# A change to a kernel

A Trainium2 kernel in Tile for eight cores. Each change is traced through the code before it is run; then its result is given, and at the end why.

## The inputs

From the reference program:

~~~python
D_MODEL = 2048
BATCH = 1
SEQ = 256
DEPTH = 2
CHUNK = 64
QB = 128
HEAD_DIM = 64
A_HEADS = 16
A_KV_HEADS = 4
WINDOW = 128
WINDOW_CHUNKS = WINDOW // CHUNK
B_HEADS = 16
KV_RANK = 256
IDX_HEADS = 8
IDX_DIM = 64
TOPK_MAX = 256
C_HEADS = 16
C_HEAD_DIM = 128
NUM_BUCKETS = 32
MAX_DISTANCE = 128
D_FF = 5632
CONV_W = 3
EPS = 1e-6
N_EVEN = (DEPTH + 1) // 2
N_ODD = DEPTH // 2
EVEN_SPLITS = (A_HEADS * HEAD_DIM, A_KV_HEADS * HEAD_DIM, A_KV_HEADS * HEAD_DIM,
               B_HEADS * HEAD_DIM, KV_RANK, IDX_HEADS * IDX_DIM, IDX_DIM, IDX_HEADS)
EVEN_IN = sum(EVEN_SPLITS)
MIX_WIDTH_EVEN = (A_HEADS + B_HEADS) * HEAD_DIM
MIX_WIDTH_ODD = C_HEADS * C_HEAD_DIM
kernel_name = 'hybrid_chunk_causal_swa_dsa_stickbreak_convffn'
_drawn_inputs = setup_float32
def setup_float32(seed: int = 0) -> dict:
    key = jax.random.key(0)
    ks = jax.random.split(key, 21)
    D = D_MODEL
    def nrm(k, shape, scale):
        return jax.random.normal(k, shape, jnp.float32) * scale
    return {
        'x': nrm(ks[0], (BATCH, SEQ, D), 1.0),
        'c': nrm(ks[1], (BATCH, D), 1.0),
        'rel_bias': nrm(ks[2], (NUM_BUCKETS, A_HEADS + B_HEADS), 0.5),
        'ada_w': nrm(ks[3], (DEPTH, D, 6 * D), D ** -0.5),
        'ada_b': nrm(ks[4], (DEPTH, 6 * D), 0.02),
        'norm_mix_g': 1.0 + nrm(ks[5], (DEPTH, D), 0.02),
        'norm_ffn_g': 1.0 + nrm(ks[6], (DEPTH, D), 0.02),
        'ev_w_in': nrm(ks[7], (N_EVEN, D, EVEN_IN), D ** -0.5),
        'ev_kv_norm_g': 1.0 + nrm(ks[8], (N_EVEN, KV_RANK), 0.02),
        'ev_w_uk': nrm(ks[9], (N_EVEN, B_HEADS, HEAD_DIM, KV_RANK), KV_RANK ** -0.5),
        'ev_w_uv': nrm(ks[10], (N_EVEN, B_HEADS, KV_RANK, HEAD_DIM), KV_RANK ** -0.5),
        'ev_sinks': nrm(ks[11], (N_EVEN, A_HEADS), 0.5),
        'ev_w_out': nrm(ks[12], (N_EVEN, MIX_WIDTH_EVEN, D), MIX_WIDTH_EVEN ** -0.5),
        'od_w_in': nrm(ks[13], (N_ODD, D, 3 * MIX_WIDTH_ODD), D ** -0.5),
        'od_w_out': nrm(ks[14], (N_ODD, MIX_WIDTH_ODD, D), MIX_WIDTH_ODD ** -0.5),
        'ffn_w_up': nrm(ks[15], (DEPTH, D, 2 * D_FF), D ** -0.5),
        'ffn_conv_w': nrm(ks[16], (DEPTH, CONV_W, 2 * D_FF), CONV_W ** -0.5),
        'ffn_conv_b': nrm(ks[17], (DEPTH, 2 * D_FF), 0.02),
        'ffn_w_down': nrm(ks[18], (DEPTH, D_FF, D), D_FF ** -0.5),
        'final_g': 1.0 + nrm(ks[19], (D,), 0.02),
    }
def setup_float32(seed=0):
    import zlib
    import numpy as np
    out = dict(_drawn_inputs(seed))
    spreads = {}
    factors = {'norm_mix_g': 3.079,
     'norm_ffn_g': 3.011,
     'ev_kv_norm_g': 8.0,
     'ev_sinks': 64.0,
     'ffn_conv_b': 3.607,
     'final_g': 8.296}
    for name, (base, spread) in spreads.items():
        noise = np.random.default_rng([zlib.crc32(name.encode()), seed]).standard_normal(out[name].shape)
        drawn = base * np.exp(spread * noise) if base else spread * noise
        out[name] = __import__('jax').numpy.asarray(drawn.astype(out[name].dtype))
    for name, factor in factors.items():
        out[name] = (out[name] * factor).astype(out[name].dtype)
    return out
def setup_inputs():
    return {k: jnp.asarray(v).astype(jnp.bfloat16) for k, v in setup_float32(0).items()}
~~~

## The kernel

This version passes the check below.

~~~python
import numpy as np
import ml_dtypes
from concourse import mybir, masks
import concourse.bass as bass
BF, F32, F16 = mybir.dt.bfloat16, mybir.dt.float32, mybir.dt.float16
AF = mybir.ActivationFunctionType
OP = mybir.AluOpType
AX = mybir.AxisListType
ET = mybir.EngineType
EPS = 1e-6
OFF = (0, 128, 320, 448, 576, 256)
NEG = -1e30
_RUNS = [(15, 165),
         (14, 27), (13, 18), (12, 14), (11, 9), (10, 7), (9, 4), (8, 4), (7, 1), (6, 1), (5, 1), (4, 1), (3, 1), (2, 1), (1, 1), (0, 1), (17, 1), (18, 1), (19, 1), (20, 1), (21, 1), (22, 1), (23, 1), (24, 4), (25, 4), (26, 7), (27, 9), (28, 14), (29, 18), (30, 27), (31, 38)]
_BUCKETS = [b for b, n in _RUNS for _ in range(n)]
def input_shard_spec():
    a = ("core_a", "core_b", "hbm")
    return {
        "x": (None, None, a),
        "norm_mix_g": (None, a), "norm_ffn_g": (None, a), "final_g": (a,),
        "ev_w_uk": (None, a, None, None), "ev_w_uv": (None, a, None, None), "ev_sinks": (None, a),
        "ev_w_out": (None, None, a), "od_w_out": (None, None, a),
        "ffn_w_down": (None, a, None),
    }
def _tables():
    k = np.arange(128)
    ident = np.eye(128)
    anti = np.eye(128)[::-1]
    nlow = -(k[:, None] >= k[None, :]).astype(np.float32)
    strict = (k[:, None] < k[None, :]).astype(np.float32)
    dmask = np.where(k[:, None] < k[None, :], 0.0, NEG)
    ones = np.ones((128, 128))
    tab = np.concatenate([ident, anti, nlow, strict, dmask, ones, -ones], axis=1)
    onehot = np.zeros((32, 384))
    onehot[np.array(_BUCKETS), np.arange(384)] = 1.0
    ch = np.arange(256) // 64
    valid = np.where(ch[None, :] <= ch[:, None], 0.0, NEG).astype(np.float32)
    sel = np.tile(np.eye(32), (4, 1))
    pick = np.zeros((4, 2, 16, 2, 2, 8))
    for h in range(4):
        for b in range(2):
            for g in range(2):
                pick[h, b, :, g, b, 4 * g + h] = 8.0 ** -1.5
    spread = np.zeros((128, 128))
    spread[:16] = np.tile(np.eye(16), (1, 8))
    sel = np.ascontiguousarray(np.concatenate([sel, pick.reshape(128, 32), spread], axis=1)).astype(np.float32)
    bf = lambda a: np.ascontiguousarray(a).astype(ml_dtypes.bfloat16)
    return bf(tab), bf(onehot), np.ascontiguousarray(valid), sel
def kernel(tc, ins, outs):
    nc = tc.nc
    V, S, T, G, SP = nc.vector, nc.scalar, nc.tensor, nc.gpsimd, nc.sync
    out = outs[0]
    assert len(_BUCKETS) == 384
    tab_np, onehot_np, valid_np, sel_np = _tables()
    tab_d, onehot_d, valid_d, sel_d = [nc.inline_tensor(a, name=n) for a, n in ((tab_np, "tab_d"), (onehot_np, "onehot_d"), (valid_np, "valid_d"), (sel_np, "sel_d"))]
    from contextlib import ExitStack
    with ExitStack() as es:
        P = es.enter_context(tc.sbuf_pool(name="p", bufs=1))
        W = es.enter_context(tc.sbuf_pool(name="w", bufs=1))
        A = es.enter_context(tc.sbuf_pool(name="a", bufs=2))
        PS = es.enter_context(tc.psum_pool(name="ps", bufs=1))
        def pt(shape, dt, name):
            return P.tile(shape, dt, name=name)
        def at(shape, dt, name, bufs=2):
            size = (4 if dt == F32 else 2) * int(np.prod(shape[1:]))
            for lim, n in ((512, 8), (1024, 8), (2048, 5)):
                if size <= lim and size > lim // 8:
                    t = A.tile([128, lim // 4], F32, name=name, tag=f"t{lim}", bufs=n)[0:shape[0]]
                    if dt != F32:
                        t = t.bitcast(dt)
                    t = t[:, 0:int(np.prod(shape[1:]))]
                    if len(shape) == 3:
                        t = t.rearrange("p (a b) -> p a b", a=shape[1])
                    return t
            return A.tile(shape, dt, name=name, tag=name, bufs=bufs)
        def ps(dt=F32, tag="mm", bufs=4, n=None):
            n = n or (512 if dt == F32 else 1024)
            return PS.tile([128, n], dt, name="ps_" + tag, tag=tag, bufs=bufs)
        def pss():
            return ps(tag="st", bufs=2)
        def psa(dt=F32):
            return ps(dt=dt, tag="at", bufs=2)
        es.enter_context(tc.manual_schedule(engines={ET.PE, ET.SP}))
        S.preload_act_table_set("natural_log_exp_and_others")
        recent = []
        ahead, split = [4], [1]
        small = []
        def one(dst, src):
            d = SP.dma_start(out=dst, in_=src)
            if len(recent) >= ahead[0]:
                tc.add_manual_dep(d.ins, recent[-ahead[0]].ins.name,
                                  mybir.DependencyInfo(mybir.DependencyClass.Sync, mybir.DependencyReason.DATA),
                                  reason="limit the loads in flight")
            recent.append(d)
            if small and len(recent) > 2:
                small.pop(0)()
        def wdma(dst, src, parts=2):
            parts = parts * split[0] if parts == 2 else parts
            n = dst.shape[1] // parts
            for i in range(parts):
                one(dst[:, n * i:n * i + n], src[:, n * i:n * i + n])
        def w4(shape, name, tag="w4"):
            return W.tile(shape, BF, name=name, tag=tag, bufs={"w4": 8, "ada": 4, "dn": 5}[tag])
        def wu(i, name):
            return W.tile([128, 8, (320, 384)[i]], BF, name=name, tag=f"wu{i}", bufs=4)
        pid = SP.partition_id()
        xin = pt([128, 2, 256], BF, "xin")
        SP.dma_start(out=xin[:], in_=ins["x"][0].rearrange("(t p) f -> p t f", p=128))
        tab = pt([128, 7, 128], BF, "tab")
        S.dma_start(out=tab[:, 0], in_=tab_d[:, 0:128])
        c16 = pt([16, 128], BF, "c16")
        S.dma_start(out=c16[:], in_=ins["c"][0].rearrange("(k p) -> k p", p=128))
        ident, anti, nlow, strict, dmask, ones, nones = [tab[:, i] for i in range(7)]
        rows = pt([18, 256], BF, "rows")
        SP.dma_start(out=rows[0:12], in_=ins["ada_b"].rearrange("l (j f) -> (l j) f", j=6)[:, bass.ds(pid * 256, 256)])
        def later(dst, src):
            def go():
                with nc.allow_non_contiguous_dma(reason="small columns"):
                    SP.dma_start(out=dst, in_=src)
            small.append(go)
        S.dma_start(out=rows[12:14], in_=ins["norm_mix_g"][:, :])
        S.dma_start(out=rows[14:16], in_=ins["norm_ffn_g"][:, :])
        S.dma_start(out=rows[16:17], in_=ins["final_g"].rearrange("(o f) -> o f", o=1))
        S.dma_start(out=rows[17:18], in_=ins["ev_kv_norm_g"][:, :])
        rb = pt([32, 4], BF, "rb")
        oneh = pt([32, 384], BF, "oneh")
        selt = pt([128, 192], F32, "selt")
        sel, pick, spread = selt[:, 0:32], selt[:, 32:64].rearrange("p (g c) -> p g c", g=2), selt[0:16, 64:192]
        valid = pt([32, 256], F32, "valid")
        sinks = pt([128, 2], BF, "sinks")
        later(rb[:, 0:2], ins["rel_bias"][:, bass.ds(pid * 2, 2)])
        later(rb[:, 2:4], ins["rel_bias"][:, bass.ds(pid * 2 + 16, 2)])
        later(sinks[:], ins["ev_sinks"][:, :].broadcast_to([128, 2]))
        later(oneh[:], onehot_d[:])
        later(tab[:, 1:7], tab_d[:, 128:896].rearrange("p (n f) -> p n f", f=128))
        later(selt[:], sel_d[:])
        for hb in range(2):
            later(valid[16 * hb:16 * hb + 16], valid_d[bass.ds(pid * 16 + hb * 128, 16), :])
        uk = pt([128, 256], BF, "uk")
        later(uk[:], ins["ev_w_uk"][0].rearrange("h d r -> (h d) r"))
        uv = pt([128, 2, 2, 64], BF, "uv")
        for t in range(2):
            later(uv[:, t], ins["ev_w_uv"][0].rearrange("h (t p) d -> p t h d", p=128)[:, t])
        cvr = pt([16, 832], BF, "cvr")
        cw_v = ins["ffn_conv_w"].rearrange("l t (g f) -> (l t g) f", g=2)
        cb_v = ins["ffn_conv_b"].rearrange("l (g f) -> (l g) f", g=2)
        later(cvr[0:12, 0:704], cw_v[:, bass.ds(pid * 704, 704)])
        later(cvr[12:16, 0:704], cb_v[:, bass.ds(pid * 704, 704)])
        ada_v = ins["ada_w"].rearrange("l (k p) (j f) -> p l k j f", p=128, j=6)
        def load_ada(l, j):
            ts = []
            for i in range(2):
                t = w4([128, 8, 256], f"ada{l}{j}{i}", "ada")
                wdma(t[:], ada_v[:, l, 8 * i:8 * i + 8, j, bass.ds(pid * 256, 256)])
                ts.append(t)
            return ts
        ada_t = {}
        for j in (1, 0):
            ada_t[0, j] = load_ada(0, j)
        win = ins["ev_w_in"][0].rearrange("(k p) f -> p k f", p=128)
        w_ix = pt([128, 2, 584], BF, "w_ix")
        wdma(w_ix[:], ins["ev_w_in"][0][bass.ds(pid * 256, 256), 2816:3400].rearrange("(k p) f -> p k f", p=128), parts=1)
        w_cl = [w4([128, 8, 256], f"w_cl{i}") for i in range(2)]
        for i in range(2):
            wdma(w_cl[i][:], win[:, 8 * i:8 * i + 8, 2560:2816])
        kvg = pid // 2
        w_kv = w4([128, 16, 128], "w_kv")
        w_qa = w4([128, 16, 128], "w_qa")
        w_qb = w4([128, 16, 128], "w_qb")
        wdma(w_qa[:], win[:, :, bass.ds(pid * 128, 128)], parts=4)
        wdma(w_kv[:, :, 0:64], win[:, :, bass.ds(kvg * 64 + 1024, 64)])
        wdma(w_kv[:, :, 64:128], win[:, :, bass.ds(kvg * 64 + 1280, 64)])
        wdma(w_qb[:], win[:, :, bass.ds(pid * 128 + 1536, 128)], parts=4)
        def load_out(name, src):
            v = src.rearrange("(k p) f -> p k f", p=128)
            ts = []
            for i in range(2):
                t = w4([128, 8, 256], f"{name}{i}")
                wdma(t[:], v[:, 8 * i:8 * i + 8])
                ts.append(t)
            return ts
        up_v = ins["ffn_w_up"].rearrange("l (k p) (g f) -> p l k g f", p=128, g=2)
        def load_up(l, ps_=(0, 1)):
            ts = {}
            for i in ps_:
                c0, cn_ = ((0, 320), (320, 384))[i]
                for g in range(2):
                    for kc in range(2):
                        n = f"up{l}{i}{g}{kc}"
                        t = wu(i, n)
                        wdma(t[:], up_v[:, l, 8 * kc:8 * kc + 8, g, bass.ds(pid * 704 + c0, cn_)], parts=4)
                        ts[i, g, kc] = t
            return ts
        def up_w(up, g, k, c0, n):
            i = 0 if c0 < 320 else 1
            c0 -= 320 * i
            return up[i, g, k // 8][:, k % 8, c0:c0 + n]
        dn5 = pt([128, 2048], BF, "dn5")
        V.memset(dn5[64:128], 0.0)
        def load_down(l):
            ts = []
            for k in range(6):
                n = 128 if k < 5 else 64
                t = w4([128, 2048], f"dn{l}{k}", "dn") if k < 5 else dn5
                wdma(t[0:n], ins["ffn_w_down"][l, OFF[k]:OFF[k] + n])
                ts.append(t)
            return ts
        ada_t[0, 2] = load_ada(0, 2)
        w_out0 = load_out("wo", ins["ev_w_out"][0])
        ada_t[0, 4] = load_ada(0, 4)
        ada_t[0, 3] = load_ada(0, 3)
        up0 = load_up(0)
        dn0 = load_down(0)
        ada_t[0, 5] = load_ada(0, 5)
        for j in (1, 0):
            ada_t[1, j] = load_ada(1, j)
        identh = pt([128, 128], F16, "identh")
        V.tensor_copy(identh[:], ident)
        identf = pt([128, 128], F32, "identf")
        V.tensor_copy(identf[:], ident)
        ones8 = pt([8, 128], F32, "ones8")
        V.memset(ones8[:], 1.0)
        onesb = pt([128, 1], BF, "onesb")
        V.memset(onesb[:], 1.0)
        ones1 = pt([128, 1], F32, "ones1")
        V.memset(ones1[:], 1.0)
        epst = pt([128, 1], F32, "epst")
        V.memset(epst[:], EPS)
        def stt(out_, in0, scalar, in1, op0, op1):
            V.scalar_tensor_tensor(out=out_, in0=in0, scalar=scalar, in1=in1, op0=op0, op1=op1)
        HM = pt([128, 8, 2, 256], F16, "HM")
        HL = pt([128, 8, 2, 256], BF, "HL")
        HF = pt([128, 8, 2, 256], F16, "HF")
        FR = HL[:].rearrange("p a b f -> p (a b f)").rearrange("p (h c R f) -> p h c R f", h=2, c=2, R=8)
        FIN = HM[:].rearrange("p a b f -> p (a b f)").bitcast(BF).rearrange("p (h c R f) -> p h c R f", h=2, c=2, R=8)
        SSQ = pt([8, 4, 128], F32, "SSQ")
        WIP = pt([16, 8, 2, 8], F32, "WIP")
        MK = pt([128, 2, 256], BF, "MK")
        FS = pt([128, 2, 8, 1], F32, "FS")
        OB = pt([128, 2, 8, 2, 128], F16, "OB")
        OBv = [OB[:, h] for h in range(2)]
        QIP = OB[0:64].rearrange("p a b c d -> p (a b c d)").bitcast(F32).rearrange("p (R h b q) -> p R h b q", R=8, h=8, b=2)
        KIP = HL[0:64].rearrange("p a b f -> p (a b f)").bitcast(F32).rearrange("p (R k) -> p R k", R=8)
        groups = [list(range(8))]
        shared = [HM[:], HL[:], HF[:], OB[:], SSQ[:], WIP[:], MK[:], FS[:]]
        cc = es.enter_context(tc.collective(replica_groups=groups, shared_outs=shared, sems=44))
        used = [0]
        def bcast(dst, src, **kw):
            sem = cc.sems[used[0]]
            used[0] += 1
            cc.remote_dma_broadcast_einops(dst, src, remote_sem=sem, **kw)
            cc.wait_inc(sem, 16, acquire=[dst])
        x = pt([128, 2, 256], F32, "x")
        pst = ps(dt=BF)
        for ft in range(2):
            for t in range(2):
                T.transpose(pst[:, ft * 256 + t * 128: ft * 256 + t * 128 + 128], xin[:, t, ft * 128:ft * 128 + 128], ident)
        V.tensor_copy(x[:].rearrange("p a b -> p (a b)"), pst[:, 0:512])
        def norm_sq(hb, full=False):
            n = 256 if full else 128
            sl = slice(128 * hb, 128 * hb + n)
            sq = at([128, 2, n], F32 if full else BF, "sq")
            for ft in range(2):
                V.tensor_tensor(out=sq[:, ft], in0=x[:, ft, sl], in1=x[:, ft, sl], op=OP.mult)
            return sq
        def norm_ssq(sq, slot, full=False):
            n = 256 if full else 128
            p = pss()
            for ft in range(2):
                T.matmul(p[0:1, 0:n], ones1[:] if full else onesb[:], sq[:, ft], start=(ft == 0), stop=(ft == 1))
            r = at([1, n], F32, "ssqrow")
            V.tensor_copy(r, p[0:1, 0:n])
            dst = SSQ[:, slot:slot + n // 128].rearrange("p a b -> p (a b)")
            bcast(dst, r, repeat="R p f -> S (R p) f")
            return dst
        def rstd_bc(src, n):
            p = pss()
            T.matmul(p[:, 0:n], ones8[:], src, start=True, stop=True)
            rs = at([128, n], F32, "rs")
            S.activation(rs, p[:, 0:n], AF.Ln, bias=epst[:], scale=1.0 / 2048)
            S.activation(rs, rs, AF.Exp, scale=-0.5)
            return rs
        src = norm_ssq(norm_sq(0, True), 0, True)
        cols = pt([128, 2, 18], F32, "cols")
        pst = ps(dt=BF)
        for ft in range(2):
            T.transpose(pst[:, ft * 32:ft * 32 + 18], rows[:, ft * 128:ft * 128 + 128], ident[0:18, 0:18])
        V.tensor_copy(cols[:], pst[:, 0:64].rearrange("p (a b) -> p a b", a=2)[:, :, 0:18])
        pst = ps()
        T.matmul(pst[0:4, 0:384], rb[:], oneh[:], start=True, stop=True)
        ubf = pt([4, 384], BF, "ubf")
        V.tensor_copy(ubf[:], pst[0:4, 0:384])
        u_d = tc.dram_tile([4, 384], BF, name="u_d")
        S.dma_start(out=u_d[:], in_=ubf[:])
        BT = pt([128, 4, 256], BF, "BT")
        ud = u_d[:]
        S.dma_start(out=BT[:], in_=bass.AP(ud.tensor, ud.offset, [[1, 128], [384, 4], [1, 256]]))
        cf = pt([16, 128], F32, "cf")
        t1 = pt([16, 128], F32, "t1")
        V.tensor_copy(cf[:], c16[:])
        V.tensor_scalar(out=t1[:], in0=cf[:], scalar1=-80.0, scalar2=None, op0=OP.max)
        S.activation(t1[:], t1[:], AF.Exp, scale=-1.0)
        S.activation(t1[:], t1[:], AF.Ln, bias=1.0)
        S.activation(t1[:], t1[:], AF.Exp, scale=-1.0)
        V.tensor_tensor(out=cf[:], in0=cf[:], in1=t1[:], op=OP.mult)
        pc = pss()
        T.matmul(pc[:, 0:16], cf[:], identf[0:16, 0:16], start=True, stop=True)
        cact = pt([128, 16, 2], F16, "cact")
        V.tensor_copy(cact[:, :, 0], pc[:, 0:16])
        V.tensor_tensor(out=cact[:, :, 1], in0=pc[:, 0:16], in1=cact[:, :, 0], op=OP.subtract)
        mods = pt([128, 12, 2], F32, "mods")
        gsc = pt([128, 4, 2], F32, "gsc")
        def mod(l, j):
            ts = ada_t[l, j]
            pm = pss()
            n = 2 if l == 0 and j < 2 else 1
            for ft in range(2):
                for k in range(16):
                    T.matmul(pm[:, n * ft:n * ft + n], ts[k // 8][:, k % 8, ft * 128:ft * 128 + 128], cact[:, k, 0:n],
                             start=(k == 0), stop=(k == 15))
            m = mods[:, l * 6 + j]
            if n == 2:
                V.tensor_reduce(out=m, in_=pm[:, 0:4].rearrange("p (a b) -> p a b", b=2), axis=AX.X, op=OP.add)
                V.tensor_tensor(out=m, in0=m, in1=cols[:, :, l * 6 + j], op=OP.add)
            else:
                V.tensor_tensor(out=m, in0=pm[:, 0:2], in1=cols[:, :, l * 6 + j], op=OP.add)
            if j in (1, 4):
                n = (12 if j == 1 else 14) + l
                stt(gsc[:, 2 * l + j // 4], m, 1.0, cols[:, :, n], OP.add, OP.mult)
        def M(l, j, ft):
            return mods[:, l * 6 + j, ft:ft + 1]
        def norm_h(src, l, which, hb, dst):
            sl = slice(128 * hb, 128 * hb + 128)
            rs = rstd_bc(src, 128)
            hf = at([128, 2, 128], F32, "hf")
            hi = at([128, 2, 128], F16, "hi")
            for ft in range(2):
                stt(hf[:, ft], x[:, ft, sl], gsc[:, 2 * l + which, ft:ft + 1], rs, OP.mult, OP.mult)
            S.activation(hi[:, 0], hf[:, 0], AF.Identity, bias=M(l, 3 * which, 0))
            V.tensor_scalar(out=hi[:, 1], in0=hf[:, 1], scalar1=M(l, 3 * which, 1), scalar2=None, op0=OP.add)
            bcast(dst[:, :, :, sl], hi, repeat="R p t f -> S p R t f")
        mod(0, 1)
        rs0 = rstd_bc(src, 256)
        mod(0, 0)
        V.memset(BT[64:128, 0:2, 192:256], NEG)
        V.memset(BT[0:64, 0:2, 0:64], NEG)
        hf0 = at([128, 2, 256], F32, "hf0")
        hi0 = at([128, 2, 256], F16, "hi0")
        lo0 = at([128, 2, 256], F16, "lo0")
        for ft in range(2):
            stt(hf0[:, ft], x[:, ft], gsc[:, 0, ft:ft + 1], rs0, OP.mult, OP.mult)
            S.activation(hi0[:, ft], hf0[:, ft], AF.Identity, bias=M(0, 0, ft))
            stt(lo0[:, ft], hf0[:, ft], M(0, 0, ft), hi0[:, ft], OP.add, OP.subtract)
        bcast(HM[:], hi0, repeat="R p t f -> S p R t f")
        qipv = HF[0:64].rearrange("p a b f -> p (a b f)").bitcast(F32).rearrange("p (b h q) -> p b h q", b=2, h=8)
        qip = [qipv[:, b] for b in range(2)]
        for pr2 in range(2):
            p = ps()
            for i in range(2):
                for n in range(4):
                    c = 128 * (2 * pr2 + i)
                    T.matmul(p[:, 256 * i:256 * i + 256], w_ix[:, n // 2, c:c + 128], (hi0, lo0)[n % 2][:, n // 2],
                             start=(n == 0), stop=(n == 3))
            for b in range(2):
                pv = p[:].rearrange("p (i b q) -> p i b q", i=2, b=2)[:, :, b]
                dv = qip[b][:, 4 * pr2:4 * pr2 + 4].rearrange("p (i o) q -> p i o q", o=2)
                S.activation(dv[:, :, 0], pv[0:64], AF.Copy)
                V.tensor_copy(dv[:, :, 1], pv[64:128])
        p = ps()
        for n in range(4):
            T.matmul(p[0:64, 0:256], w_ix[:, n // 2, 512:576], (hi0, lo0)[n % 2][:, n // 2], start=(n == 0), stop=(n == 3))
        for b in range(2):
            for n in range(4):
                T.matmul(p[:, 256 + 8 * b:264 + 8 * b], (hi0, lo0)[n % 2][:, n // 2, 128 * b:128 * b + 128], w_ix[:, n // 2, 576:584],
                         start=(n == 0), stop=(n == 3))
        kip = at([64, 256], F32, "kip")
        V.tensor_copy(kip, p[0:64, 0:256])
        wip = at([128, 2, 8], F32, "wip")
        V.tensor_copy(wip[:].rearrange("p a b -> p (a b)"), p[:, 256:272])
        for b in range(2):
            bcast(QIP[:, :, :, b], qip[b], rearrange="R d h (S q) -> S d R h q")
        bcast(KIP, kip, repeat="R d k -> S d R k")
        bcast(WIP[:], wip[:], rearrange="R (S q) b h -> S q R b h")
        sinkf = pt([128, 2], F32, "sinkf")
        nsink = pt([128, 2], F32, "nsink")
        V.tensor_copy(sinkf[:], sinks[:])
        V.tensor_scalar(out=nsink[:], in0=sinkf[:], scalar1=-1.0, scalar2=None, op0=OP.mult)
        ukT = pt([128, 2, 128], BF, "ukT")
        pst = ps(dt=BF)
        for t in range(2):
            T.transpose(pst[:, t * 128:t * 128 + 128], uk[:, t * 128:t * 128 + 128], ident)
        V.tensor_copy(ukT[:].rearrange("p a b -> p (a b)"), pst[:, 0:256])
        for i in range(2):
            V.tensor_copy(cvr[:, 704 + 64 * i:768 + 64 * i], cvr[:, 256:320])
        cw = pt([128, 7, 16], F32, "cw")
        pst = ps(dt=BF)
        for j in range(6):
            c0 = OFF[j] if j < 5 else 704
            T.transpose(pst[:, j * 16:j * 16 + 16], cvr[:, c0:c0 + 128], ident[0:16, 0:16])
        V.tensor_copy(cw[:, 0:6].rearrange("p a b -> p (a b)"), pst[:, 0:96])
        for g in range(2):
            V.tensor_copy(cw[64 * g:64 * g + 64, 6, 0:8], cw[64 * g:64 * g + 64, 5, g:16:2])
        def conv_cols(l, j, g):
            if j < 5:
                return [cw[:, j, l * 6 + t * 2 + g:l * 6 + t * 2 + g + 1] for t in range(3)] + \
                       [cw[:, j, 12 + 2 * l + g:13 + 2 * l + g]]
            return [cw[:, 6, l * 3 + t:l * 3 + t + 1] for t in range(3)] + [cw[:, 6, 6 + l:7 + l]]
        KA = [pt([128, 256], F16, f"KA{h}") for h in range(2)]
        KB = [pt([128, 256], F16, f"KB{h}") for h in range(2)]
        for h in range(2):
            V.memset(KA[h][64 * (1 - h):64 * (1 - h) + 64], 0.0)
            V.memset(KB[h][64 * (1 - h):64 * (1 - h) + 64], 0.0)
        VA = pt([128, 2, 192], F16, "VA")
        VB = pt([128, 2, 192], F16, "VB")
        V.memset(VA[:], 0.0)
        V.memset(VB[:], 0.0)
        cn = pt([128, 2, 256], F16, "cn")
        qa = pt([128, 256], F16, "qa")
        qb = pt([128, 256], F16, "qb")
        kvgc = cols[:, :, 17]
        ALL = slice(0, 256)
        st = {}
        def hk(H, k, sl):
            return H[:, k // 2, k % 2, sl]
        def l0_scores():
            QIs = at([64, 256], F32, "QIs")
            V.tensor_reduce(out=QIs, in_=QIP.rearrange("p R h b q -> p (h b q) R"), axis=AX.X, op=OP.add)
            pk = pss()
            for R in range(8):
                T.matmul(pk[0:64, 0:128], identf[0:64, 0:64], KIP[:, R, 0:128], start=(R == 0), stop=(R == 7))
            KIs = at([64, 256], F32, "KIs")
            S.activation(KIs[:, 0:128], pk[0:64, 0:128], AF.Copy)
            V.tensor_reduce(out=KIs[:, 128:256], in_=KIP[:, :, 128:256].rearrange("p R k -> p k R"), axis=AX.X, op=OP.add)
            w16 = at([16, 16], F32, "w16")
            V.tensor_reduce(out=w16[:], in_=WIP[:].rearrange("p R b h -> p (b h) R"), axis=AX.X, op=OP.add)
            pw = pss()
            T.matmul(pw[:, 0:16], spread, w16[:], start=True, stop=True)
            we = at([128, 2, 16], F32, "we")
            for g in range(2):
                V.tensor_tensor(out=we[:, g], in0=pw[:, 0:16], in1=pick[:, g], op=OP.mult)
            wv = at([128, 2], F32, "wv")
            V.tensor_reduce(out=wv[:], in_=we[:], axis=AX.X, op=OP.add)
            p = psa()
            for g in range(2):
                T.matmul(p[:, 256 * g:256 * g + 256], QIs[:, 128 * g:128 * g + 128], KIs, start=True, stop=True)
            r = at([128, 2, 256], F32, "ridx")
            for g in range(2):
                V.tensor_scalar(out=r[:, g], in0=p[:, 256 * g:256 * g + 256], scalar1=0.0, scalar2=wv[:, g:g + 1], op0=OP.max, op1=OP.mult)
            st["r"] = r
        def l0_topk():
            r = st["r"]
            p2 = psa()
            for g in range(2):
                T.matmul(p2[0:32, 0:256], sel, r[:, g], start=(g == 0), stop=(g == 1))
            sc = at([32, 256], F32, "sc")
            V.tensor_tensor(out=sc, in0=p2[0:32, 0:256], in1=valid[:], op=OP.add)
            for i in range(8):
                m8 = at([32, 8], F32, "m8")
                V.max(out=m8[:], in_=sc)
                V.match_replace(out=sc, in_to_replace=m8[:], in_values=sc, imm_value=-3e38)
            V.tensor_scalar(out=sc, in0=sc, scalar1=-2e38, scalar2=NEG, op0=OP.is_gt, op1=OP.mult)
            mb = at([32, 256], BF, "mb")
            V.tensor_tensor(out=mb, in0=sc, in1=valid[:], op=OP.add)
            bcast(MK[:, 0, 0:128], mb[0:16, 0:128], repeat="R p f -> S (R p) f")
            bcast(MK[:, 1], mb[16:32], repeat="R p f -> S (R p) f")
        def l0_proj_c():
            pcl = ps()
            for rt in range(2):
                for k in range(16):
                    T.matmul(pcl[:, 256 * rt:256 * rt + 256], w_cl[k // 8][:, k % 8, 128 * rt:128 * rt + 128], hk(HM, k, ALL),
                             start=(k == 0), stop=(k == 15))
            craw = at([128, 2, 256], F32, "craw")
            csq = at([128, 2, 256], BF, "csq")
            S.activation(craw.rearrange("p a b -> p (a b)"), pcl[:], AF.Copy)
            S.activation(csq, craw, AF.Square)
            st["craw"], st["csq"] = craw, csq
        def l0_norm_c():
            craw, csq = st["craw"], st["csq"]
            p = pss()
            for rt in range(2):
                T.matmul(p[:, 0:256], ones, csq[:, rt], start=(rt == 0), stop=(rt == 1))
            rs = at([128, 256], F32, "crs")
            S.activation(rs, p[:, 0:256], AF.Ln, bias=epst[:], scale=1.0 / 256)
            S.activation(rs, rs, AF.Exp, scale=-0.5)
            for rt in range(2):
                stt(cn[:, rt], craw[:, rt], kvgc[:, rt:rt + 1], rs, OP.mult, OP.mult)
        def l0_proj_a():
            pq = ps()
            for k in range(16):
                T.matmul(pq[:, 0:256], w_qa[:, k], hk(HM, k, ALL), start=(k == 0), stop=(k == 15))
            S.activation(qa[:], pq[:, 0:256], AF.Copy, scale=0.125)
            for k in range(16):
                T.matmul(pq[:, 256:512], w_kv[:, k], hk(HM, k, ALL), start=(k == 0), stop=(k == 15))
            kv = at([128, 256], F16, "kvt")
            S.activation(kv, pq[:, 256:512], AF.Copy)
            S.activation(KA[0][0:64, :], pq[0:64, 256:512], AF.Copy)
            S.activation(KA[1][64:128, :], pq[0:64, 256:512], AF.Copy)
            pv = psa(F16)
            for b in range(2):
                T.transpose(pv[:, 128 * b:128 * b + 128], kv[:, 128 * b:128 * b + 128], identh[:])
            V.tensor_copy(VA[:, :, 64:128], pv[:, 0:256].rearrange("p (b f) -> p b f", b=2)[:, :, 64:128])
        def l0_proj_b():
            pq = ps()
            for k in range(16):
                T.matmul(pq[:, 0:256], w_qb[:, k], hk(HM, k, ALL), start=(k == 0), stop=(k == 15))
            S.activation(qb[:], pq[:, 0:256], AF.Copy, scale=0.125)
            pk = ps()
            for rt in range(2):
                T.matmul(pk[:, 0:256], ukT[:, rt], cn[:, rt], start=(rt == 0), stop=(rt == 1))
            for b in range(2):
                for rt in range(2):
                    T.matmul(pk[:, 256 + 128 * b:384 + 128 * b], cn[:, rt, 128 * b:128 * b + 128], uv[:, rt].rearrange("p h d -> p (h d)"),
                             start=(rt == 0), stop=(rt == 1))
            for h in range(2):
                S.activation(KB[h][64 * h:64 * h + 64, :], pk[64 * h:64 * h + 64, 0:256], AF.Copy)
                S.activation(VB[:, :, 128 * h:128 * h + 64],
                             pk[:, 256:512].rearrange("p (b f) -> p b f", b=2)[:, :, 64 * h:64 * h + 64], AF.Copy)
        opay = [None, None]
        def attend_s(hb, q, K, bt, dsa):
            nk = 128 * (hb + 1)
            sco = psa()
            sv = sco[:, 0:2 * nk].rearrange("p (h k) -> p h k", h=2)
            for h in range(2):
                T.matmul(sv[:, h], q[:, 128 * hb:128 * hb + 128], K[h][:, 0:nk], start=True, stop=False)
                if dsa:
                    T.matmul(sv[:, h], ident, MK[:, hb, 0:nk], start=False, stop=False)
                T.matmul(sv[:, h], anti, BT[:, bt + h, 256 - nk:256], start=False, stop=True)
            nm = at([128, 2], F32, "nm")
            V.tensor_reduce(out=nm[:], in_=sv, axis=AX.X, op=OP.max, negate=True)
            if not dsa:
                V.tensor_tensor(out=nm[:], in0=nm[:], in1=nsink[:], op=OP.min)
            pr = at([128, 2, 256], F16, "pr")
            den = at([128, 2], F32, "den")
            for h in range(2):
                S.activation(pr[:, h, 0:nk], sv[:, h], AF.Exp, bias=nm[:, h:h + 1], accum_out=den[:, h:h + 1])
            if not dsa:
                es_ = at([128, 2], F32, "es")
                V.tensor_tensor(out=es_[:], in0=nm[:], in1=sinkf[:], op=OP.add)
                S.activation(es_[:], es_[:], AF.Exp)
                V.tensor_tensor(out=den[:], in0=den[:], in1=es_[:], op=OP.add)
            V.reciprocal(out=den[:], in_=den[:])
            for h in range(2):
                if dsa:
                    V.tensor_scalar(out=pr[:, h, 0:nk], in0=pr[:, h, 0:nk], scalar1=den[:, h:h + 1], scalar2=None, op0=OP.mult)
                else:
                    S.activation(pr[:, h, 0:nk], pr[:, h, 0:nk], AF.Copy, scale=den[:, h:h + 1])
            return pr
        def attend_o(hb, pr, Vp, vcols, slot):
            nkt = hb + 1
            nk = 128 * nkt
            ptp = psa(F16)
            for h in range(2):
                for kt in range(nkt):
                    c = (h * nkt + kt) * 128
                    T.transpose(ptp[:, c:c + 128], pr[:, h, 128 * kt:128 * kt + 128], identh[:])
            pT = at([128, 4, 128], F16, "pT")
            if slot == 0:
                S.activation(pT[:, 0:2 * nkt].rearrange("p a b -> p (a b)"), ptp[:, 0:2 * nk], AF.Copy)
            else:
                V.tensor_copy(pT[:, 0:2 * nkt].rearrange("p a b -> p (a b)"), ptp[:, 0:2 * nk])
            po = pss()
            n = 0
            for h in range(2):
                for kt in range(nkt):
                    T.matmul(po[:, 0:128], Vp[:, kt, vcols[h]:vcols[h] + 128], pT[:, h * nkt + kt],
                             start=(n == 0), stop=(n == 2 * nkt - 1))
                    n += 1
            if slot == 0:
                opay[hb] = at([128, 2, 128], F16, "opay")
            S.activation(opay[hb][:, slot], po[:, 0:128], AF.Copy)
            if slot == 1:
                bcast(OBv[hb], opay[hb], repeat="R p t f -> S p R t f")
        def mix_out(l, hb, w):
            sl = slice(128 * hb, 128 * hb + 128)
            p = ps()
            for ft in range(2):
                for k in range(16):
                    R, t = (k % 8, k // 8) if l == 0 else (k // 2, k % 2)
                    T.matmul(p[:, 128 * ft:128 * ft + 128], w[k // 8][:, k % 8, 128 * ft:128 * ft + 128], OBv[hb][:, R, t],
                             start=(k == 0), stop=(k == 15))
            for ft in range(2):
                stt(x[:, ft, sl], p[:, 128 * ft:128 * ft + 128], M(l, 2, ft), x[:, ft, sl], OP.mult, OP.add)
        mid = [pt([128, 6, 128], F16, f"mid{h}") for h in range(2)]
        for h in range(2):
            V.memset(mid[h][64:128, 5], 0.0)
        pend = []
        turn = [0]
        def pu():
            turn[0] += 1
            return psa() if turn[0] % 3 == 2 else ps()
        def ffn_up(l, hb, up, js, hook=None, flush=False):
            lo = 0 if hb == 0 else 126
            n = 128 if hb == 0 else 130
            off = n - 128
            def tap(p, acc, c, d):
                if hb == 0:
                    stt(acc[:, d:128], p[:, 0:128 - d], c, acc[:, d:128], OP.mult, OP.add)
                else:
                    stt(acc, p[:, 2 - d:130 - d], c, acc, OP.mult, OP.add)
            def first(p, acc, cs):
                S.activation(acc, p[:, off:off + 128], AF.Identity, scale=cs[2], bias=cs[3])
            def clamp(g, np_):
                t = at([128, 128], F32, "gt")
                V.tensor_scalar(out=t[0:np_], in0=g, scalar1=-80.0, scalar2=None, op0=OP.max)
                return t[0:np_]
            def later_gate(dst, t, g, v):
                pend.append(lambda: V.tensor_tensor(out=v, in0=g, in1=v, op=OP.mult))
                pend.append(lambda: V.tensor_tensor(out=dst, in0=v, in1=t, op=OP.mult))
            def step():
                if pend:
                    pend.pop(0)()
            for j in js:
                p = pu()
                if j == 5:
                    for k in range(16):
                        for g in range(2):
                            T.matmul(p[64 * g:64 * g + 64, 0:n], up_w(up, g, k, OFF[5], 64), hk(HF, k, slice(lo, lo + n)),
                                     start=(k == 0), stop=(k == 15))
                else:
                    for k in range(16):
                        T.matmul(p[:, 0:n], up_w(up, 0, k, OFF[j], 128), hk(HF, k, slice(lo, lo + n)),
                                 start=(k == 0), stop=(k == 15))
                if hook:
                    hook()
                    hook = None
                acc = at([128, 128], F32, "acc0")[:]
                cs = conv_cols(l, j, 0)
                first(p, acc, cs)
                tap(p, acc, cs[1], 1)
                step()
                tap(p, acc, cs[0], 2)
                step()
                acc1 = at([128, 128], F32, "acc1")[:]
                if j == 5:
                    t = clamp(acc[0:64], 64)
                    V.tensor_copy(acc1[0:64], acc[64:128])
                    S.activation(t, t, AF.Exp, scale=-1.0)
                    S.activation(t, t, AF.Ln, bias=1.0)
                    S.activation(t, t, AF.Exp, scale=-1.0)
                    later_gate(mid[hb][0:64, 5], t, acc[0:64], acc1[0:64])
                    continue
                t = clamp(acc, 128)
                p = pu()
                for k in range(16):
                    T.matmul(p[:, 0:n], up_w(up, 1, k, OFF[j], 128), hk(HF, k, slice(lo, lo + n)),
                             start=(k == 0), stop=(k == 15))
                cs = conv_cols(l, j, 1)
                first(p, acc1, cs)
                S.activation(t, t, AF.Exp, scale=-1.0)
                S.activation(t, t, AF.Ln, bias=1.0)
                S.activation(t, t, AF.Exp, scale=-1.0)
                tap(p, acc1, cs[1], 1)
                tap(p, acc1, cs[0], 2)
                later_gate(mid[hb][:, j], t, acc, acc1)
            if flush:
                step()
                step()
        pays = {}
        def ffn_down(l, hb, c, dn, qs=(0, 1)):
            if 0 in qs:
                pays[hb, c] = at([128, 8, 128], BF, "pay")
            pay = pays[hb, c]
            for q in qs:
                p = ps()
                for i, k in enumerate((0, 1, 5, 2, 3, 4)):
                    wk = dn[k][:].rearrange("p (s c f) -> p c s f", c=2, f=128)
                    T.matmul(p[:].rearrange("p (s f) -> p s f", s=4), mid[hb][:, k], wk[:, c, 4 * q:4 * q + 4],
                             start=(i == 0), stop=(i == 5))
                dst = pay[:, 4 * q:4 * q + 4].rearrange("p a b -> p (a b)")
                if q == 0:
                    S.activation(dst, p[:], AF.Copy)
                else:
                    V.tensor_copy(dst, p[:])
            if 1 in qs:
                bcast(FR[:, hb, c], pay[:], rearrange="R p S f -> S p R f")
        def ffn_sum(l, hb, c):
            sl = slice(128 * hb, 128 * hb + 128)
            p = pss()
            for R in range(8):
                T.matmul(p[:, 0:128], FR[:, hb, c, R], ident, start=(R == 0), stop=(R == 7))
            stt(x[:, c, sl], p[:, 0:128], M(l, 5, c), x[:, c, sl], OP.mult, OP.add)
        KT = pt([128, 2, 256], F16, "KT")
        VC = pt([128, 2, 256], F16, "VC")
        QT = [None, None]
        def l1_q(hb, wq, hook=None):
            sl = slice(128 * hb, 128 * hb + 128)
            QT[hb] = at([128, 2, 128], F16, "QT")
            pq = ps()
            for h in range(2):
                for k in range(16):
                    T.matmul(pq[:, 128 * h:128 * h + 128], wq[k // 8][:, k % 8, 128 * h:128 * h + 128], hk(HM, k, sl),
                             start=(k == 0), stop=(k == 15))
                if hook and h == 0:
                    hook()
            S.activation(QT[hb].rearrange("p a b -> p (a b)"), pq[:, 0:256], AF.Copy, scale=128.0 ** -0.5)
        def l1_k(hb, wk):
            sl = slice(128 * hb, 128 * hb + 128)
            pk = ps()
            for h in range(2):
                for k in range(16):
                    T.matmul(pk[:, 128 * h:128 * h + 128], wk[k // 8][:, k % 8, 128 * h:128 * h + 128], hk(HM, k, sl),
                             start=(k == 0), stop=(k == 15))
            V.tensor_copy(KT[:, :, sl], pk[:, 0:256].rearrange("p (a b) -> p a b", a=2))
        def l1_v(hb, wv, hook=None):
            sl = slice(128 * hb, 128 * hb + 128)
            pv = ps()
            for k in range(16):
                T.matmul(pv[:, 0:256], hk(HM, k, sl), wv[k // 8][:, k % 8], start=(k == 0), stop=(k == 15))
                if hook and k == 8:
                    hook()
            V.tensor_copy(VC[:, hb], pv[:, 0:256])
        def l1_s(hb):
            nkt = hb + 1
            n = 2 * nkt * 128
            pz = psa()
            for kt in range(nkt):
                for h in range(2):
                    c = (2 * kt + h) * 128
                    T.matmul(pz[:, c:c + 128], KT[:, h, 128 * kt:128 * kt + 128], QT[hb][:, h], start=True, stop=True)
            e = at([128, 512], F32, "e")
            S.activation(e[:, 0:n], pz[:, 0:n], AF.Abs)
            S.activation(e[:, 0:n], e[:, 0:n], AF.Exp, scale=-1.0)
            S.activation(e[:, 0:n], e[:, 0:n], AF.Ln, bias=1.0)
            sp = at([128, 4, 128], F16, "sp")
            stt(sp[:, 0:2 * nkt].rearrange("p a b -> p (a b)"), pz[:, 0:n], 0.0, e[:, 0:n], OP.max, OP.add)
            for h in range(2):
                V.tensor_tensor(out=sp[:, 2 * hb + h], in0=sp[:, 2 * hb + h], in1=strict, op=OP.mult)
            st["sp", hb] = sp
        def l1_o(hb):
            nkt = hb + 1
            n = 2 * nkt * 128
            sp = st["sp", hb]
            pa = psa()
            for kt in range(nkt):
                for h in range(2):
                    c = (2 * kt + h) * 128
                    o = pa[:, c:c + 128]
                    T.matmul(o, KT[:, h, 128 * kt:128 * kt + 128], QT[hb][:, h], start=True, stop=False)
                    if kt == hb:
                        T.matmul(o, ident, dmask, start=False, stop=False)
                    else:
                        T.matmul(o, nones, sp[:, 2 * hb + h], start=False, stop=False)
                    T.matmul(o, nlow, sp[:, 2 * kt + h], start=False, stop=True)
            st["pa", hb] = pa
        def l1_v_o(hb):
            nkt = hb + 1
            n = 2 * nkt * 128
            pa = st["pa", hb]
            a = at([128, 4, 128], F16, "aw")
            S.activation(a[:, 0:2 * nkt].rearrange("p a b -> p (a b)"), pa[:, 0:n], AF.Exp)
            po = pss()
            for h in range(2):
                for kt in range(nkt):
                    T.matmul(po[:, 128 * h:128 * h + 128], VC[:, kt, 128 * h:128 * h + 128], a[:, 2 * kt + h],
                             start=(kt == 0), stop=(kt == nkt - 1))
            op_ = at([128, 2, 128], F16, "opay")
            V.tensor_copy(op_[:].rearrange("p a b -> p (a b)"), po[:, 0:256])
            bcast(OBv[hb], op_[:], repeat="R p t f -> S p R t f")
        def final_ssq(hb):
            sl = slice(128 * hb, 128 * hb + 128)
            sq = at([128, 2, 128], BF, "sq")
            S.activation(sq[:], x[:, :, sl], AF.Square)
            p = pss()
            for ft in range(2):
                T.matmul(p[:, 0:1], sq[:, ft], ones[:, 0:1], start=(ft == 0), stop=(ft == 1))
            r = at([128, 1], F32, "fssq")
            V.tensor_copy(r[:], p[:, 0:1])
            bcast(FS[:, hb], r[:], repeat="R p o -> S p R o")
        def final_send(hb, c):
            sl = slice(128 * hb, 128 * hb + 128)
            xg = at([128, 128], BF, "xg")
            pf = psa(BF)
            V.tensor_scalar(out=xg, in0=x[:, c, sl], scalar1=cols[:, c, 16:17], scalar2=None, op0=OP.mult)
            T.transpose(pf[:, 0:128], xg, ident)
            xt = at([128, 128], BF, "xt")
            S.activation(xt, pf[:, 0:128], AF.Copy)
            bcast(FIN[:, hb, c], xt, repeat="R p f -> S p R f")
        def final_out(hb):
            s = at([128, 1], F32, "fs")
            V.tensor_reduce(out=s[:], in_=FS[:, hb].rearrange("p r o -> p (r o)"), axis=AX.X, op=OP.add)
            S.activation(s[:], s[:], AF.Ln, bias=epst[:], scale=1.0 / 2048)
            S.activation(s[:], s[:], AF.Exp, scale=-0.5)
            o = w4([128, 2048], f"o{hb}")
            ov = o[:].rearrange("p (R c f) -> p c R f", R=8, c=2)
            V.tensor_scalar(out=ov[:, 0], in0=FIN[:, hb, 0], scalar1=s[:], scalar2=None, op0=OP.mult)
            V.tensor_scalar(out=ov[:, 1, 0:5], in0=FIN[:, hb, 1, 0:5], scalar1=s[:], scalar2=None, op0=OP.mult)
            S.activation(ov[:, 1, 5:8], FIN[:, hb, 1, 5:8], AF.Copy, scale=s[:])
            SP.dma_start(out=out[0, 128 * hb:128 * hb + 128, :], in_=o[:])
        l0_proj_c()
        l0_scores()
        l0_topk()
        l0_norm_c()
        mod(0, 2)
        l0_proj_a()
        l0_proj_b()
        pa0 = attend_s(0, qa, KA, 0, False)
        pa1 = attend_s(1, qa, KA, 0, False)
        pb0 = attend_s(0, qb, KB, 2, True)
        attend_o(0, pa0, VA, (64, 0), 0)
        pb1 = attend_s(1, qb, KB, 2, True)
        attend_o(0, pb0, VB, (0, 64), 1)
        attend_o(1, pa1, VA, (64, 0), 0)
        attend_o(1, pb1, VB, (0, 64), 1)
        mix_out(0, 0, w_out0)
        s0 = norm_ssq(norm_sq(0), 2)
        mod(0, 4)
        mod(0, 3)
        norm_h(s0, 0, 1, 0, HF)
        odv = ins["od_w_in"][0].rearrange("(k p) (j f) -> p k j f", p=128, j=3)
        od = []
        for j in range(3):
            ts = []
            for i in range(2):
                t = w4([128, 8, 256], f"od{j}{i}")
                wdma(t[:], odv[:, 8 * i:8 * i + 8, j, bass.ds(pid * 256, 256)])
                ts.append(t)
            od.append(ts)
        ahead[0], split[0] = 5, 2
        up1 = load_up(1, (0,))
        w_out1 = load_out("wo1", ins["od_w_out"][0])
        ada_t[1, 2] = load_ada(1, 2)
        ada_t[1, 4] = load_ada(1, 4)
        ada_t[1, 3] = load_ada(1, 3)
        up1.update(load_up(1, (1,)))
        es.enter_context(tc.manual_schedule(engines={ET.Activation, ET.DVE}))
        S_ = {}
        def go(name, slot):
            def f():
                S_[name] = norm_ssq(S_[name], slot)
            return f
        mix_out(0, 1, w_out0)
        S_["b"] = norm_sq(1)
        go("b", 3)()
        ffn_up(0, 0, up0, [0])
        ffn_up(0, 0, up0, [1], lambda: norm_h(S_["b"], 0, 1, 1, HF))
        ffn_up(0, 0, up0, [5, 2, 3, 4])
        ffn_up(0, 1, up0, [0, 1, 5], flush=True)
        ffn_down(0, 0, 0, dn0)
        ffn_down(0, 0, 1, dn0)
        ffn_up(0, 1, up0, [2], flush=True)
        mod(0, 5)
        ffn_sum(0, 0, 0)
        ffn_sum(0, 0, 1)
        S_["a"] = norm_sq(0)
        ffn_up(0, 1, up0, [3], go("a", 0))
        mod(1, 1)
        mod(1, 0)
        ffn_up(0, 1, up0, [4], flush=True)
        ffn_down(0, 1, 0, dn0, [0])
        norm_h(S_["a"], 1, 0, 0, HM)
        ffn_down(0, 1, 0, dn0, [1])
        ffn_down(0, 1, 1, dn0)
        dn1 = load_down(1)
        ada_t[1, 5] = load_ada(1, 5)
        l1_q(0, od[0])
        ffn_sum(0, 1, 0)
        l1_k(0, od[1])
        ffn_sum(0, 1, 1)
        S_["b"] = norm_sq(1)
        l1_v(0, od[2], go("b", 1))
        l1_s(0)
        mod(1, 2)
        norm_h(S_["b"], 1, 0, 1, HM)
        l1_o(0)
        l1_v_o(0)
        l1_k(1, od[1])
        mix_out(1, 0, w_out1)
        S_["a"] = norm_sq(0)
        mod(1, 4)
        l1_q(1, od[0], go("a", 2))
        mod(1, 3)
        l1_v(1, od[2], lambda: norm_h(S_["a"], 1, 1, 0, HF))
        l1_s(1)
        l1_o(1)
        ffn_up(1, 0, up1, [0])
        ffn_up(1, 0, up1, [1], lambda: l1_v_o(1))
        ffn_up(1, 0, up1, [5], flush=True)
        mix_out(1, 1, w_out1)
        S_["b"] = norm_sq(1)
        ffn_up(1, 0, up1, [2], go("b", 3))
        ffn_up(1, 0, up1, [3], lambda: norm_h(S_["b"], 1, 1, 1, HF))
        ffn_up(1, 0, up1, [4])
        ffn_up(1, 1, up1, [0, 1, 5], flush=True)
        ffn_down(1, 0, 0, dn1)
        ffn_down(1, 0, 1, dn1)
        ffn_up(1, 1, up1, [2], flush=True)
        mod(1, 5)
        ffn_sum(1, 0, 0)
        ffn_sum(1, 0, 1)
        ffn_up(1, 1, up1, [3], lambda: final_ssq(0))
        ffn_up(1, 1, up1, [4], flush=True)
        final_send(0, 0)
        final_send(0, 1)
        ffn_down(1, 1, 0, dn1)
        ffn_down(1, 1, 1, dn1)
        ffn_sum(1, 1, 0)
        final_send(1, 0)
        ffn_sum(1, 1, 1)
        final_ssq(1)
        final_send(1, 1)
        final_out(0)
        final_out(1)
~~~

## The check

Each version is built for the chip and then run in the instruction-level simulator with its race detector on. The run must end, and the outputs must be finite and agree with the reference within bounds. A version can fail by a data race, a semaphore race, a deadlock, NaN or inf, wrong values, a read of memory that it has not written, or a refusal by the build. The simulator fills memory that was never written with NaN and refuses most reads of bytes that still belong to an earlier tile. Tile gives a tile its slot at its first write; tiles of one tag take their slots in the order in which the code first writes them, while other ready work may be reordered; a deadlock over slots is found when the kernel is built.

## Change 1, to the kernel above

~~~diff
--- before.py
+++ after.py
@@ -592,15 +592,18 @@
             lo = 0 if hb == 0 else 126
             n = 128 if hb == 0 else 130
             off = n - 128
-            def tap(p, acc, c, d):
+            def tap(p, acc, c, d, dst=None):
+                dst = acc if dst is None else dst
                 if hb == 0:
-                    stt(acc[:, d:128], p[:, 0:128 - d], c, acc[:, d:128], OP.mult, OP.add)
+                    stt(dst[:, d:128], p[:, 0:128 - d], c, acc[:, d:128], OP.mult, OP.add)
+                    if dst is not acc:
+                        V.tensor_copy(dst[:, 0:d], acc[:, 0:d])
                 else:
-                    stt(acc, p[:, 2 - d:130 - d], c, acc, OP.mult, OP.add)
+                    stt(dst, p[:, 2 - d:130 - d], c, acc, OP.mult, OP.add)
             def first(p, acc, cs):
                 S.activation(acc, p[:, off:off + 128], AF.Identity, scale=cs[2], bias=cs[3])
             def clamp(g, np_):
-                t = at([128, 128], F32, "gt")
+                t = at([128, 128], F16, "gt")
                 V.tensor_scalar(out=t[0:np_], in0=g, scalar1=-80.0, scalar2=None, op0=OP.max)
                 return t[0:np_]
             def later_gate(dst, t, g, v):
@@ -628,18 +631,20 @@
                 first(p, acc, cs)
                 tap(p, acc, cs[1], 1)
                 step()
-                tap(p, acc, cs[0], 2)
+                y = at([128, 128], F16, "y0")[:]
+                tap(p, acc, cs[0], 2, y)
                 step()
                 acc1 = at([128, 128], F32, "acc1")[:]
+                y1 = at([128, 128], F16, "y1")[:]
                 if j == 5:
-                    t = clamp(acc[0:64], 64)
-                    V.tensor_copy(acc1[0:64], acc[64:128])
+                    t = clamp(y[0:64], 64)
+                    V.tensor_copy(y1[0:64], y[64:128])
                     S.activation(t, t, AF.Exp, scale=-1.0)
                     S.activation(t, t, AF.Ln, bias=1.0)
                     S.activation(t, t, AF.Exp, scale=-1.0)
-                    later_gate(mid[hb][0:64, 5], t, acc[0:64], acc1[0:64])
+                    later_gate(mid[hb][0:64, 5], t, y[0:64], y1[0:64])
                     continue
-                t = clamp(acc, 128)
+                t = clamp(y, 128)
                 p = pu()
                 for k in range(16):
                     T.matmul(p[:, 0:n], up_w(up, 1, k, OFF[j], 128), hk(HF, k, slice(lo, lo + n)),
@@ -650,8 +655,8 @@
                 S.activation(t, t, AF.Ln, bias=1.0)
                 S.activation(t, t, AF.Exp, scale=-1.0)
                 tap(p, acc1, cs[1], 1)
-                tap(p, acc1, cs[0], 2)
-                later_gate(mid[hb][:, j], t, acc, acc1)
+                tap(p, acc1, cs[0], 2, y1)
+                later_gate(mid[hb][:, j], t, y, y1)
             if flush:
                 step()
                 step()
@@ -834,11 +839,11 @@
         ffn_up(0, 0, up0, [0])
         ffn_up(0, 0, up0, [1], lambda: norm_h(S_["b"], 0, 1, 1, HF))
         ffn_up(0, 0, up0, [5, 2, 3, 4])
+        mod(0, 5)
         ffn_up(0, 1, up0, [0, 1, 5], flush=True)
         ffn_down(0, 0, 0, dn0)
         ffn_down(0, 0, 1, dn0)
         ffn_up(0, 1, up0, [2], flush=True)
-        mod(0, 5)
         ffn_sum(0, 0, 0)
         ffn_sum(0, 0, 1)
         S_["a"] = norm_sq(0)
@@ -859,11 +864,11 @@
         S_["b"] = norm_sq(1)
         l1_v(0, od[2], go("b", 1))
         l1_s(0)
-        mod(1, 2)
         norm_h(S_["b"], 1, 0, 1, HM)
         l1_o(0)
         l1_v_o(0)
         l1_k(1, od[1])
+        mod(1, 2)
         mix_out(1, 0, w_out1)
         S_["a"] = norm_sq(0)
         mod(1, 4)
~~~

### Trace

1. The hunks, in order.
 - `tap` gains `dst`; for `hb == 0` it adds a copy of columns 0:d.
 - `clamp` makes `gt` F16, still tag `t512`.
 - The gate path gains F16 tiles `y0` and `y1` in `t512`, written by the second tap. For j = 5, `y1` replaces `acc1` as the copy target.
 - `later_gate` takes `y`, `y1` instead of `acc`, `acc1`.
 - `mod(0, 5)` moves before the first `ffn_up(0, 1, ...)`.
 - `mod(1, 2)` moves from after `l1_s(0)` to before `mix_out(1, 0, ...)`.

2. Does every element of `dst` get written, with the right value? For `hb == 0`, d = 2, `stt` writes `dst[:, 2:128]` from `p[:, 0:126]` and `acc[:, 2:128]`. The copy fills `dst[:, 0:2]` from `acc[:, 0:2]`. Column 0 of `acc` holds `first` alone and column 1 also has the d = 1 tap, so both are final. The d = 1 call passes no `dst`, `dst is acc` holds, and it stays in place. For `hb == 1` the `stt` covers all 128 columns. The full tile is written before `clamp` reads `y`.

3. Operands. `scalar_tensor_tensor` has one PSUM tensor `p` and one SBUF tensor `acc`, with an F16 SBUF output; the Trainium skill's PSUM page allows VectorE at most one PSUM tensor input, and the narrow-write trouble concerns PSUM outputs only. For j = 5, `V.tensor_copy(y1[0:64], y[64:128])` has a single input. The deferred products read `y[0:64]`, `y1[0:64]`, `t` and write `mid`, all starting at partition 0, so no pair of SBUF inputs starts in different quadrants.

4. Slots of `t512`. An F16 `[128, 128]` is 256 bytes per partition, above 512 // 8 = 64, so `gt`, `y0`, `y1` share the eight 512-byte slots with `acc0`, `acc1`, `rs`, `hi`, `sq`, `ssqrow` and others. First writes per ordinary j run `acc0`, `y0`, `gt`, `acc1`, `y1`: five instead of three. Could a first write wait for a slot whose last read stands later on DVE? The products of j are popped at the two `step()` calls of the next j. Worst is the hook `norm_h`, which writes `rs` and `hi` before the next `acc0`. Counted from `gt` of j: `acc1` +1, `y1` +2, `rs` +3, `hi` +4, `acc0` +5, `y0` +6, then the second `step()` reads `gt` and `y1`.
 From `y0` of j, the next `y0` is +7, and `y0` of j was last read at the first step. Eight slots suffice, so no first write lands on a live tile.

5. Other boundaries. `ffn_up(0, 0, [5, 2, 3, 4])` ends with two pending products, and `mod(0, 5)` takes no `at` tile. Before `ffn_up(0, 1, [3], go("a", 0))` a flush has emptied `pend`. The `[4]` that follows finds only the products of j = 3. The hook `l1_v_o(1)` adds one `opay` of 512 bytes; its `aw` is 1024 bytes and goes to another tag. `final_ssq` adds one `sq`. None exceeds the two of step 4. For j = 5 `acc1` is requested but never written, and a slot is given at the first write, so it takes none.

6. `mod(0, 5)` earlier: does PE meet weights whose load depends on later PE work? The SP order is `up0`, `dn0`, then `ada_t[0, 5]`. Two loads of `ada` are live at once. The pair for (0, 5) reuses that of (0, 4), which `mod(0, 4)` read before `norm_h(s0, ...)`. `dn0` has its five slots free at the start, plus `dn5`. So the load completes without any later PE work. `M(0, 5, c)` is first read by `ffn_sum(0, 0, 0)`, after the new place.

7. `mod(1, 2)` later: the pair it holds is next wanted by `ada_t[1, 3]`, loaded after `ada_t[1, 4]`. SP then goes on to part 1 of `up1`, `dn1` and (1, 5). What PE does before the new place, namely the matmul of `norm_h(S_["b"], 1, 0, 1, HM)`, `l1_o(0)`, `l1_v_o(0)` and `l1_k(1, od[1])`, needs of the loaded weights only `od` tiles issued earlier. Nothing there needs (1, 3) or what follows. `mix_out(1, 0, w_out1)` reads `M(1, 2, ft)` just after the new place, so the value is written. No cycle forms. Its `pss()` tile comes after `po` of `l1_v_o(0)`, whose reader `V.tensor_copy(op_...)` precedes it in code.

8. The range of the F16 `gt`. `clamp` writes max(y, -80); then `S.activation(t, t, AF.Exp, scale=-1.0)` writes exp(-t) back into `t`. At -80 that is 5.5e34, which F32 held and F16 does not: the largest F16 is 65504, and ln 65504 is about 11.09. Any gate value below about -11.1 overflows the tile. The clamp bound of -80 no longer guards the dtype.

9. Do gate values go below -11.1? `norm_ffn_g` is 3.011 times about 1, and the modulation multiplies by 1 + s. silu of a unit normal has rms near 0.6 and `ada_w` has scale D^-0.5, so s has deviation near 0.6. The rms of h is about 3.0 × 1.17, plus a shift near 0.6: roughly 3.5. `ffn_w_up` has D^-0.5, so the pre-convolution value has deviation near 3.5. The three taps of scale 3^-0.5 keep that on average, with per-channel spread because the sum of three squared taps varies. The bias is near 0.07. So -11.1 is about 3.1 deviations, passed by roughly one value in a thousand or more. Per layer there are 5632 × 256 = 1.44 million gate values, so more than a thousand overflow.

10. What follows the overflow? ScalarE computes in FP32 internally, but the result is stored to F16, where a value such as e^12 = 162755 becomes inf. `Ln` with bias 1.0 reads inf and gives inf. `Exp` with scale -1.0 gives 0. The gate times 0 is 0, where the true sigmoid is below 1.6e-5, so finite outputs could well stay near the reference. The products `y * y1` stay in the hundreds, far below 65504. F16 rounding elsewhere is about 5e-4 relative, or near 4e-3 through the log for large arguments, comparable to the bf16 already used.
 The harm is therefore inf in an intermediate SBUF tile, not in `out`. The kernel's masks use -1e30 and -3e38 rather than infinities, and the former clamp kept this exponential finite.

11. Weighing. Slots, operands, the partial copy and both moved `mod` calls close. The one fault is the F16 write of exp(-t), met on every schedule in the first `ffn_up` of layer 0, as inf on the way. The forecast is failure by inf. The remaining chance of passing rests on the inf being tolerated, since it decays to 0 before `mid`.

Verdict before the run: it produces NaN or inf (chance of passing: 17 in 100).

### Result

The version produced NaN or inf.

~~~text
concourse.bass_interp.WorkerFailure: Worker process crashed during simulation: 1 (exit code 1), 2 (exit code 1), 3 (exit code 1), 4 (exit code 1), 5 (exit code 1), 7 (exit code 1)
Worker 1 raised bass_rust.NonfiniteError: gt_1165 has 73 nonfinite elements, 0.445556640625%
(The other workers' errors are in this exception's `raised`, and on stderr.)
~~~

## Trying a fix

Step 8 found this fault. `gt_1165` is a tile of `clamp`, and 73 of its 16384 elements, the printed 0.4456 %, are nonfinite on worker 1. One repair is a bound that F16 survives; -11.0 keeps the F16 tile. The other -80.0 serves F32 `t1`.

~~~diff
--- before.py
+++ after.py
@@ -605,5 +605,5 @@
             def clamp(g, np_):
                 t = at([128, 128], F16, "gt")
-                V.tensor_scalar(out=t[0:np_], in0=g, scalar1=-80.0, scalar2=None, op0=OP.max)
+                V.tensor_scalar(out=t[0:np_], in0=g, scalar1=-11.0, scalar2=None, op0=OP.max)
                 return t[0:np_]
             def later_gate(dst, t, g, v):
~~~

The exponential now peaks at e^11, about 59874, below 65504, so every stored intermediate is finite. Below -11 the sigmoid stays at 1.7e-5 instead of falling further; for a gate of -20 the gate product is off by about 3.3e-4, small beside ordinary values. F16 rounding of the logarithm, about 4e-3, remains and could still strain the bounds. Slots and order are unchanged, and the build accepted them. Passing is likely. Chance of passing: 88 in 100.

The patched version passed the check.

The run confirms the cure: with the bound at -11.0 the F16 exponential stays finite and the outputs agree with the reference; the patched version was not run on a chip. No order is added, and the change is kept whole. What it gives up is the sigmoid below -11, now held near 1.7e-5. Another place is the dtype in `clamp`: F32 there would keep -80 but undo that line.

## Why change 1 failed

The deciding rule is F16's range against the code's bound: each intermediate written to `t` has to stay within F16's finite range, up to 65504, and the check refuses a nonfinite value in a tile even where later steps would turn it into 0. Before the change an F32 `gt` held the same three activations down to the bound of -80.

On a chip only the checker objects, as far as is shown: the ScalarE page of the Trainium skill has Exp of -Inf give 0, close to the true sigmoid, if Ln of inf stays inf, which is not stated and not run.

The trace in hindsight. The forecast was right, and step 8 decided it. Step 9's "one value in a thousand or more" is in keeping with the reported tile's share, about 4.5 in a thousand, though one tile is not the average over a layer.

The result settles the doubt of step 11, whether an inf that would decay to 0 is tolerated: the check does not tolerate it and stops at the tile that holds it. Step 11 placed the fault in the first `ffn_up` of layer 0; the message does not show which call owns the tile.

The patched version keeps the F16 `y0`, `y1` and `gt` and both moved `mod` calls. Its pass agrees with the slot, operand and order checks of steps 2 to 7, with step 10's range of the F16 products, and with its estimate that F16 rounding through the log stays within the bounds.

To carry over. When a scratch tile is narrowed to F16, evaluate every intermediate stored in it at the clamp's bound, not only the final value: a bound of -80 chosen for F32 lets exp(-t) overflow F16 from about -11.1 on.
